# A change to a kernel

A Trainium2 kernel in Tile for eight cores. Each change is traced through the code before it is run; then its result is given, and at the end why.

## The inputs

From the reference program:

~~~python
D_MODEL = 1024
BATCH = 1
SEQ = 512
DEPTH = 1
CHUNK = 64
NORM_EPS = 1e-6
GDN_HEADS = 4
GDN_DK = 64
GDN_DV = 64
GDN_CONV = 4
DIFF_HEADS = 4
DIFF_DV = 64
DIFF_DQK = DIFF_DV // 2
Q_BLOCK = 128
SGU_GROUPS = 4
SGU_DG = 64
SGU_LEN = 128
SWA_HEADS = 4
SWA_KV_HEADS = 2
SWA_DH = 64
WINDOW = 128
WIN_CHUNKS = WINDOW // CHUNK
N_EXPERTS = 16
N_EXPERT_GROUPS = 4
EXPERTS_PER_GROUP = N_EXPERTS // N_EXPERT_GROUPS
TOP_K = 2
D_EXPERT = 512
GDN_W = GDN_HEADS * GDN_DV
DIFF_W = DIFF_HEADS * DIFF_DV
SGU_W = SGU_GROUPS * SGU_DG
SWA_W = SWA_HEADS * SWA_DH
SWA_KV_W = SWA_KV_HEADS * SWA_DH
D_MIX = GDN_W + DIFF_W + SGU_W + SWA_W
GDN_QKV = 2 * GDN_HEADS * GDN_DK + GDN_W
DIFF_QK = DIFF_HEADS * 2 * DIFF_DQK
SPLIT_SIZES = (GDN_QKV, GDN_W, GDN_HEADS, GDN_HEADS, DIFF_QK, DIFF_QK, DIFF_W, 2 * SGU_W, SWA_W, SWA_KV_W, SWA_KV_W)
D_IN = sum(SPLIT_SIZES)
kernel_name = "hybrid_parallel_heads_moe_encoder"
~~~

The reference program's inputs, by name, type and shape, before any split over the cores:

~~~text
x: bfloat16 [1, 512, 1024]
c: bfloat16 [1, 1024]
norm1: bfloat16 [1, 1024]
norm2: bfloat16 [1, 1024]
w_ada: bfloat16 [1, 1024, 6144]
b_ada: bfloat16 [1, 6144]
w_in: bfloat16 [1, 1024, 2824]
b_in: bfloat16 [1, 2824]
w_out: bfloat16 [1, 1024, 1024]
b_out: bfloat16 [1, 1024]
conv_w: bfloat16 [1, 4, 768]
a_log: bfloat16 [1, 4]
dt_bias: bfloat16 [1, 4]
gdn_norm: bfloat16 [1, 64]
lam_q1: bfloat16 [1, 32]
lam_k1: bfloat16 [1, 32]
lam_q2: bfloat16 [1, 32]
lam_k2: bfloat16 [1, 32]
diff_norm: bfloat16 [1, 64]
sgu_norm: bfloat16 [1, 4, 64]
sgu_w: bfloat16 [1, 4, 128, 128]
sgu_b: bfloat16 [1, 4, 128]
sinks: bfloat16 [1, 4]
router_w: bfloat16 [1024, 16]
router_b: bfloat16 [16]
w_gate: bfloat16 [1, 16, 1024, 512]
w_up: bfloat16 [1, 16, 1024, 512]
w_down: bfloat16 [1, 16, 512, 1024]
final_norm: bfloat16 [1024]
~~~

## The kernel

This version passes the check below. Parts that the changes do not touch are left out, as marked.

~~~python
import numpy as np
import ml_dtypes
import concourse.bass as bass
import concourse.tile as tile
from concourse import mybir
F = mybir.dt.float32
B = mybir.dt.bfloat16
ALU = mybir.AluOpType
AF = mybir.ActivationFunctionType
AX = mybir.AxisListType
RG = [list(range(8))]
EPS = 1e-6
NEG = -1.0e30
DBG = None
def dbg(name, ap):
    if DBG is not None:
        DBG(name, ap)
def input_shard_spec():
    r = ("core_a", "core_b", "hbm")
    return {
        "c": (None, r),
        "w_ada": (None, r, None),
        "w_gate": (None, r, None, None),
        "w_up": (None, r, None, None),
        "w_down": (None, r, None, None),
    }
def _common_consts():
    i = np.arange(128)
    a, b = i[:, None], i[None, :]
    same = lambda n: (a // n) == (b // n)
    tabs = [
        a == b,
        (a <= b) & same(64),
        same(64),
        (a < b) & same(64),
        same(16),
        same(32) & ~same(16),
        same(64) & ~same(32),
        (a // 32 == b // 32) & (a % 16 == b % 16),
        ((b // 16) % 2 == 0) & (a == a),
        ((b // 16) % 2 == 1) & (a == a),
    ]
    return np.concatenate([t.astype(np.float32) for t in tabs], axis=1)
def _core_consts():
    out = np.zeros((8, 128, 768), np.float32)
    p = np.arange(128)[:, None].astype(np.float64)
    for r in range(8):
# ... lines 48 to 58 left out
        out[r, :, 512:] = bw
    return out
def kernel(tc, ins, outs):
    nc = tc.nc
    V, S, G, T, Q = nc.vector, nc.scalar, nc.gpsimd, nc.tensor, nc.sync
    out = outs[0]
    pid = nc.partition_id()
    why = "derived from the core index, which is in range(8)"
    def rng(v, n):
        return nc.s_assert_within(v, 0, n, skip_runtime_bounds_check_because=why)
    h = rng(pid >> 1, 3)
    par = rng(pid & 1, 1)
    ctab = nc.inline_tensor(_common_consts().astype(ml_dtypes.bfloat16), name="ctab")
    ktab = nc.inline_tensor(_core_consts().reshape(8 * 128, 768), name="ktab")
    dtab = nc.inline_tensor(
        np.broadcast_to(np.concatenate([16.0 - np.arange(16), 4.0 - np.arange(4)])[None], (128, 20)).astype(np.float32),
        name="dtab")
    import contextlib
    with contextlib.ExitStack() as st:
        P0 = st.enter_context(tc.sbuf_pool(name="p0", bufs=1))
        def t0(shape, dt, name):
            return P0.tile(shape, dt, name=name)
        cT = t0([128, 1], B, "cT")
        Q.dma_start(out=cT[:], in_=ins["c"][0, :].rearrange("(p o) -> p o", o=1))
        wada = t0([128, 6144], B, "wada")
        wa = ins["w_ada"][0]
        Q.dma_start(out=wada[:, 0:2048], in_=wa[:, 0:2048])
        cb = t0([128, 10 * 128], B, "cb")
        S.dma_start(out=cb[:, 0:128], in_=ctab[:, 0:128])
        xt = t0([128, 4, 1024], B, "xt")
        xv = ins["x"][0].rearrange("(t p) d -> p t d", p=128)
        for t in range(4):
            (S if t % 2 == 0 else Q).dma_start(out=xt[:, t, :], in_=xv[:, t, :])
        vec = t0([72, 128], B, "vec")
        G.dma_start(out=vec[0:48, :], in_=ins["b_ada"][0].rearrange("(r p) -> r p", p=128))
        G.dma_start(out=vec[48:56, :], in_=ins["norm1"][0].rearrange("(r p) -> r p", p=128))
        W = t0([128, 8, 392], B, "W")
        wv = ins["w_in"][0].rearrange("(k p) c -> p k c", p=128)
        h2 = rng(pid >> 2, 1)
        par_kv = par * (64 * h2 - 64 * h)
        segs = [
            (256 + 64 * h) + par * (1032 - 256),
            (512 + 64 * h) + par * (2312 - 512),
            (0 + 64 * h) + par * (1288 - 0),
            (768 + 64 * h) + par * (2568 - 768) + par_kv,
            (1800 + 64 * h) + par * (1544 - 1800),
            (2056 + 64 * h) + par * (2696 - 2056) + par_kv,
        ]
        segs = [rng(v, 2824 - 64) for v in segs]
        for s in range(6):
            (Q if s % 2 == 0 else S).dma_start(out=W[:, :, s * 64:(s + 1) * 64], in_=wv[:, :, bass.ds(segs[s], 64)])
        wab = ins["w_in"][0][:, 1024:1032].rearrange("(k p) (two four) -> p k two four", p=128, two=2)
        for j in range(2):
            G.dma_start(out=W[:, :, 384 + j:385 + j], in_=wab[:, :, j, bass.ds(h, 1)])
        vh = t0([16, 128], B, "vh")
        G.memset(vh[:], 0.0)
        cw = ins["conv_w"][0]
        G.dma_start(out=vh[0:4, 0:64], in_=cw[:, bass.ds(256 + 64 * h, 64)])
        G.dma_start(out=vh[0:4, 64:128], in_=cw[:, bass.ds(512 + 64 * h, 64)])
        G.dma_start(out=vh[4:8, 0:64], in_=cw[:, bass.ds(64 * h, 64)])
        for s in range(6):
            G.dma_start(out=vh[8 + s // 2:9 + s // 2, (s % 2) * 64:(s % 2) * 64 + 64], in_=ins["b_in"][0:1, bass.ds(segs[s], 64)])
        G.dma_start(out=vh[11:12, 0:64], in_=ins["gdn_norm"][0:1, :])
        G.dma_start(out=vh[11:12, 64:128], in_=ins["sgu_norm"][0, bass.ds(h, 1), :])
        G.dma_start(out=vh[12:13, 0:64], in_=ins["diff_norm"][0:1, :])
        G.dma_start(out=cb[:, 128:], in_=ctab[:, 128:])
        bc1 = t0([128, 5], B, "bc1")
        bab = ins["b_in"][:, 1024:1032].rearrange("o (two four) -> o two four", two=2)
        G.dma_start(out=bc1[:, 0:1], in_=ins["a_log"][0:1, bass.ds(h, 1)].to_broadcast([128, 1]))
        G.dma_start(out=bc1[:, 1:2], in_=ins["dt_bias"][0:1, bass.ds(h, 1)].to_broadcast([128, 1]))
        G.dma_start(out=bc1[:, 2:3], in_=ins["sinks"][0:1, bass.ds(h, 1)].to_broadcast([128, 1]))
        G.dma_start(out=bc1[:, 3:4], in_=bab[:, 0, bass.ds(h, 1)].to_broadcast([128, 1]))
        G.dma_start(out=bc1[:, 4:5], in_=bab[:, 1, bass.ds(h, 1)].to_broadcast([128, 1]))
        lamv = t0([128, 4, 32], B, "lamv")
        for i, n in enumerate(["lam_q1", "lam_k1", "lam_q2", "lam_k2"]):
            G.dma_start(out=lamv[:, i, :], in_=ins[n][0:1, :].to_broadcast([128, 32]))
        sgw = t0([128, 128], B, "sgw")
        G.dma_start(out=sgw[:], in_=ins["sgu_w"][0, bass.ds(h, 1), :, :].rearrange("o i j -> (o i) j"))
        sgb = t0([64, 128], B, "sgb")
        G.dma_start(out=sgb[:], in_=ins["sgu_b"][0, bass.ds(h, 1), :].to_broadcast([64, 128]))
        kt = t0([128, 768], F, "kt")
        Q.dma_start(out=kt[:], in_=ktab[bass.ds(pid * 128, 128), :])
        Q.dma_start(out=wada[:, 2048:], in_=wa[:, 2048:])
        G.dma_start(out=vec[56:64, :], in_=ins["norm2"][0].rearrange("(r p) -> r p", p=128))
        G.dma_start(out=vec[64:72, :], in_=ins["b_out"][0].rearrange("(r p) -> r p", p=128))
        xo = t0([64, 1024], B, "xo")
        G.dma_start(out=xo[:], in_=ins["x"][0, bass.ds(pid * 64, 64), :])
        rw = t0([128, 8, 16], B, "rw")
        G.dma_start(out=rw[:], in_=ins["router_w"].rearrange("(k p) e -> p k e", p=128))
        rb = t0([64, 16], B, "rb")
        G.dma_start(out=rb[:], in_=ins["router_b"].rearrange("(o e) -> o e", o=1).to_broadcast([64, 16]))
        dt_ = t0([128, 20], F, "dt_")
        G.dma_start(out=dt_[:], in_=dtab[:, :])
        fn = t0([128, 512], B, "fn")
        fnv = ins["final_norm"].rearrange("(ch o c) -> ch o c", ch=2, o=1)
        for j in range(4):
            for ch in range(2):
                q0 = j * 32 + ch * 16
                G.dma_start(out=fn[q0:q0 + 16, :], in_=fnv[ch].to_broadcast([16, 512]))
        wout = t0([128, 4, 2, 1024], B, "wout")
        wo = ins["w_out"][0].rearrange("(two par h p) c -> two p h par c", two=2, par=2, h=4)
        for two in range(2):
            for pp in range(2):
                Q.dma_start(out=wout[two * 64:(two + 1) * 64, :, pp, :], in_=wo[two][:, :, pp, :])
        wg = t0([128, 2, 8, 512], B, "wg")
        wu = t0([128, 2, 8, 512], B, "wu")
        wd = t0([128, 2, 4, 1024], B, "wd")
        for e in range(2):
            Q.dma_start(out=wg[:, e], in_=ins["w_gate"][0, e].rearrange("(k p) f -> p k f", p=128))
            Q.dma_start(out=wu[:, e], in_=ins["w_up"][0, e].rearrange("(k p) f -> p k f", p=128))
        for e in range(2):
            Q.dma_start(out=wd[:, e], in_=ins["w_down"][0, e].rearrange("(m p) c -> p m c", p=128))
        identb = cb[:, 0:128]
        cf = t0([128, 10 * 128], F, "cf")
        G.tensor_copy(cf[:, 0:128], cb[:, 0:128])
        G.tensor_copy(cf[:, 128:], cb[:, 128:])
        ident, tri, blk64, strict, bd16, e32, e64, pairM, ch0, ch1 = [cf[:, i * 128:(i + 1) * 128] for i in range(10)]
        ones = t0([128, 128], F, "ones")
        G.memset(ones[:], 1.0)
        epst = t0([128, 1], F, "epst")
        G.memset(epst[:], EPS)
        one1 = t0([128, 1], F, "one1")
        G.memset(one1[:], 1.0)
        mod = t0([128, 48], F, "mod")
        rstd4 = t0([128, 4], F, "rstd4")
        om = t0([128, 8, 2, 64], B, "om")
        with contextlib.ExitStack() as st1:
            P1 = st1.enter_context(tc.sbuf_pool(name="p1", bufs=1))
            PW = st1.enter_context(tc.psum_pool(name="pw", bufs=7))
            PS = st1.enter_context(tc.psum_pool(name="ps", bufs=1))
            def pw(shape=(128, 512), dt=F, name="w"):
                return PW.tile(list(shape), dt, name=name, tag="w")
            def t1(shape, dt, name):
                return P1.tile(shape, dt, name=name)
            small = PS.tile([128, 512], F, name="small")
# ... lines 194 to 203 left out
            V.tensor_copy(snd1[:], pa[:, 0:32])
            with tc.collective(replica_groups=RG, shared_outs=[rec1[:]], sems=1) as cc:
                (rs,) = cc.sems
                inc = cc.remote_dma_broadcast_einops(rec1[:], snd1[:], remote_sem=rs, repeat="R p f -> S p R f")
                cc.wait_inc(rs, inc, acquire=[rec1[:]])
            vps = pw((128, 512), B, name="vps")
            T.transpose(vps[:, 0:72], vec[:], identb[0:72, 0:72])
            vecT = t1([128, 72], F, "vecT")
            V.tensor_copy(vecT[:, 0:56], vps[:, 0:56])
            T.transpose(vps[:, 80:96], vh[:], identb[0:16, 0:16])
            vhT = t1([128, 16], F, "vhT")
            V.tensor_copy(vhT[:], vps[:, 80:96])
            ssq = t1([128, 4], F, "ssq")
            junk = t1([128, 1024], F, "junk")
            for t in range(4):
                S.activation(junk[:], xt[:, t, :], AF.Square, accum_out=ssq[:, t:t + 1])
            nc.scalar.preload_act_table_set("natural_log_exp_and_others")
            lnr = t1([128, 4], F, "lnr")
            S.activation(lnr[:], ssq[:], AF.Ln, scale=1.0 / 1024, bias=epst[:])
            S.activation(rstd4[:], lnr[:], AF.Exp, scale=-0.5)
            dg = t1([128, 4, 128], F, "dg")
            for t in range(4):
                V.tensor_scalar(dg[:, t, :], ident, rstd4[:, t:t + 1], None, ALU.mult)
# ... lines 227 to 249 left out
            for k in range(8):
                S.activation(Whi[:, k, 0:386], W[:, k, 0:386], AF.Copy, scale=A1[:, k:k + 1])
                V.scalar_tensor_tensor(Wlo[:, k, 0:386], W[:, k, 0:386], A1[:, k:k + 1], Whi[:, k, 0:386], ALU.mult, ALU.subtract)
            pZ = [pw(name=f"pz{i}") for i in range(3)]
            for k in range(8):
                for i in (2, 0, 1):
                    for src in (Whi, Wlo):
                        T.matmul(pZ[i][:], src[:, k, i * 128:(i + 1) * 128], xT[:, k, :],
                                 start=(k == 0 and src is Whi), stop=(k == 7 and src is Wlo))
            for i in range(3):
                for k in range(8):
                    T.matmul(small[:, 2 * i:2 * i + 2], W[:, k, i * 128:(i + 1) * 128], s1[:, k, :], start=(k == 0), stop=(k == 7))
            for k in range(8):
                for j in range(2):
                    T.matmul(small[:, 8:10], s1[:, k, j:j + 1].to_broadcast([128, 128]), W[:, k, 384:386],
                             start=(k == 0 and j == 0), stop=(k == 7 and j == 1))
            for t in range(4):
                for k in range(8):
                    for src in (Whi, Wlo):
                        T.matmul(small[:, 16 + 2 * t:18 + 2 * t], xT[:, k, t * 128:(t + 1) * 128], src[:, k, 384:386],
                                 start=(k == 0 and src is Whi), stop=(k == 7 and src is Wlo))
            cst = t1([128, 4], F, "cst")
            V.tensor_reduce(cst[:, 0:3], small[:, 0:6].rearrange("p (i two) -> p i two", two=2), AX.X, ALU.add)
            V.tensor_tensor(cst[:, 0:3], cst[:, 0:3], vhT[:, 8:11], ALU.add)
            with tc.If(par == 0) as cmp:
                _even(tc, nc, locals())
            with cmp.Else():
                _odd(tc, nc, locals())
            snd2 = t1([128, 64], F, "snd2")
            rec2 = t1([128, 8, 64], F, "rec2")
            pa2 = pw(name="pa2")
            for m in range(32):
                T.matmul(pa2[:, 2 * m:2 * m + 2], wada[:, 2048 + m * 128:2048 + (m + 1) * 128], chl[:], start=True, stop=True)
            V.tensor_copy(snd2[:], pa2[:, 0:64])
            with tc.collective(replica_groups=RG, shared_outs=[rec2[:]], sems=1) as cc:
                (rs,) = cc.sems
                inc = cc.remote_dma_broadcast_einops(rec2[:], snd2[:], remote_sem=rs, repeat="R p f -> S p R f")
                cc.wait_inc(rs, inc, acquire=[rec2[:]])
            vps2 = pw((128, 512), B, name="vps2")
            T.transpose(vps2[:, 0:72], vec[:], identb[0:72, 0:72])
            vecU = t0([128, 72], F, "vecU")
            V.tensor_copy(vecU[:], vps2[:, 0:72])
            V.tensor_reduce(mod[:, 16:48], rec2[:].rearrange("p r (m two) -> p m r two", two=2), AX.XY, ALU.add)
            V.tensor_tensor(mod[:, 16:48], mod[:, 16:48], vecU[:, 16:48], ALU.add)
        dbg("mod", mod[:])
        dbg("om", om[:])
        _tail(tc, nc, locals())
def _split(nc, om, r0, src):
    V, S = nc.vector, nc.scalar
    sv = src.rearrange("p (s t) -> p s t", s=8)
    S.copy(om[r0:r0 + 64, :, 0, :], sv)
    V.tensor_tensor(om[r0:r0 + 64, :, 1, :], sv, om[r0:r0 + 64, :, 0, :], ALU.subtract)
def _even(tc, nc, L):
    V, S, G, T = nc.vector, nc.scalar, nc.gpsimd, nc.tensor
    pw, pZ, rbc, cst, small, vhT, bc1 = (L[n] for n in ("pw", "pZ", "rbc", "cst", "small", "vhT", "bc1"))
    ident, identb, tri, blk64, strict, bd16, e32, e64 = (L[n] for n in ("ident", "identb", "tri", "blk64", "strict", "bd16", "e32", "e64"))
    epst, om, rstd4 = L["epst"], L["om"], L["rstd4"]
    with tc.sbuf_pool(name="pe", bufs=1) as PE_:
        slots = {}
# ... lines 309 to 312 left out
        def t(shape, name, dt=F):
            return PE_.tile(list(shape), dt, name=name, tag=slots.get(name, name))
# ... lines 315 to 338 left out
        sg = t((64, 512), "sg")
# ... lines 340 to 343 left out
        nps = pw()
        T.matmul(nps[:], blk64, sqt[:], start=True, stop=True)
        zab = t((128, 4, 2), "zab")
        cab = t((128, 2), "cab")
        V.tensor_tensor(cab[:], small[:, 8:10], bc1[:, 3:5], ALU.add)
        V.tensor_tensor(zab[:], small[:, 16:24].rearrange("p (t j) -> p t j", j=2), rstd4[:].unsqueeze(2).to_broadcast([128, 4, 2]), ALU.mult)
        V.tensor_tensor(zab[:], zab[:], cab[:].unsqueeze(1).to_broadcast([128, 4, 2]), ALU.add)
        aa = t((128, 4), "aa")
        V.tensor_scalar(aa[:], zab[:, :, 0], bc1[:, 1:2], None, ALU.add)
        nab = t((128, 4), "nab")
        V.scalar_tensor_tensor(nab[:], aa[:], -1.0, aa[:], ALU.mult, ALU.min)
        nc.scalar.preload_act_table_set("natural_log_exp_and_others")
        rn = t((128, 512), "rn")
        S.activation(rn[:], nps[:], AF.Ln, bias=epst[:])
        S.activation(rn[:], rn[:], AF.Exp, scale=-0.5)
        sp = t((128, 4), "sp")
# ... lines 360 to 390 left out
        DT = t((128, 512), "DT")
# ... lines 392 to 394 left out
        MS = t((128, 512), "MS")
        G.tensor_tensor(v4(MS[:]), v4(DT[:]), bc4(strict), ALU.mult)
        MI = t((128, 512), "MI")
# ... lines 398 to 405 left out
        KK = pw()
        for i in range(4):
            T.matmul(KK[:, i * 128:(i + 1) * 128], kv[0:64, i * 128:(i + 1) * 128], kv[0:64, i * 128:(i + 1) * 128], start=True, stop=True)
        KQ = pw()
        for i in range(4):
            T.matmul(KQ[:, i * 128:(i + 1) * 128], kv[0:64, i * 128:(i + 1) * 128], q[:, i * 128:(i + 1) * 128], start=True, stop=True)
        NT = t((128, 512), "NT")
# ... lines 413 to 415 left out
        AT = t((128, 512), "AT")
# ... lines 417 to 419 left out
        R = t((128, 4, 128), "R")
# ... lines 421 to 425 left out
        V.tensor_tensor(ktl[:], tkv[:, :, 0:64], b64(et[:]), ALU.mult)
        def mm4(lhsT, rhs, name):
            ps = pw(name=name)
            for i in range(4):
                s_ = slice(i * 128, (i + 1) * 128)
                T.matmul(ps[:, s_], lhsT[:, s_], rhs[:, s_], start=True, stop=True)
            return ps
        def tr4(src, name):
            ps = pw(name=name)
            for i in range(4):
                s_ = slice(i * 128, (i + 1) * 128)
                T.transpose(ps[:, s_], src[:, s_], ident)
            return ps
        def sb(ps, name, eng):
            o = t((128, 512), name)
            if eng is S:
                S.copy(o[:], ps[:])
            else:
                eng.tensor_copy(o[:], ps[:])
            return o
        def addp(ps, y, name):
            o = t((128, 512), name)
            V.tensor_tensor(o[:], ps[:], y[:], ALU.add)
            return o
        BT = t((128, 512), "BT")
        G.tensor_tensor(v4(BT[:]), v4(NT[:]), bc4(bd16), ALU.mult)
        ET = t((128, 512), "ET")
# ... lines 453 to 469 left out
        Z = sb(mm4(E3, Y4, "zz"), "Z", V)
# ... lines 471 to 474 left out
        UW = addp(mm4(Y5, V1, "u1"), UW0, "UW")
# ... lines 476 to 512 left out
        orr = t((64, 512), "orr")
        S.activation(orr[:], ops_[0:64, :], AF.Ln, scale=1.0 / 64, bias=epst[0:64, :])
        S.activation(orr[:], orr[:], AF.Exp, scale=-0.5)
        oF = t((64, 512), "oF")
        V.tensor_tensor(oF[:], po[0:64, :], orr[:], ALU.mult)
        V.scalar_tensor_tensor(oF[:], oF[:], vhT[0:64, 11:12], sg[:], ALU.mult, ALU.mult)
        dbg("oF", oF[:])
        _split(nc, om, 0, oF[:])
        gt = pw(name="gt")
        for i in range(4):
# ... lines 523 to 538 left out
        for i in range(4):
            T.matmul(mx[0:64, i * 128:(i + 1) * 128], vs[:, i, :], wT[:], start=True, stop=True)
        oc = t((64, 512), "oc")
        sgn = t((64, 1), "sgn")
        V.tensor_copy(sgn[:], vhT[64:128, 11:12])
        V.scalar_tensor_tensor(v4(oc[:]), v4(mx[0:64, :]), sgn[:], L["sgb"][:].unsqueeze(1).to_broadcast([64, 4, 128]), ALU.mult, ALU.add)
        G.tensor_tensor(oc[:], oc[:], g2[0:64, :], ALU.mult)
        dbg("oc", oc[:])
        _split(nc, om, 64, oc[:])
def _odd(tc, nc, L):
    V, S, G, T = nc.vector, nc.scalar, nc.gpsimd, nc.tensor
    pw, pZ, rbc, cst, vhT, bc1, kt = (L[n] for n in ("pw", "pZ", "rbc", "cst", "vhT", "bc1", "kt"))
    ident, blk64, epst, om, lamv = (L[n] for n in ("ident", "blk64", "epst", "om", "lamv"))
    with tc.sbuf_pool(name="po", bufs=1) as PO, tc.sbuf_pool(name="pob", bufs=3) as POB:
        def t(shape, name, dt=F):
            return PO.tile(list(shape), dt, name=name)
# ... lines 555 to 565 left out
        VV = t((128, 4, 128), "VV")
# ... lines 567 to 580 left out
        for i in (3, 2, 1, 0):
# ... lines 582 to 584 left out
            for m in range(2):
                ps = pw(name="sc")
                T.matmul(ps[:, 0:n], zq[32 * m:32 * m + 32, qs], zk[32 * m:32 * m + 32, 0:n], start=True, stop=True)
                s_ = POB.tile([128, 512], F, name=f"s{m}")
                V.scalar_tensor_tensor(s_[:, 0:n], ps[:, 0:n], 32 ** -0.5, kt[:, 512 - n:512], ALU.mult, ALU.add)
                nm = POB.tile([128, 1], F, name=f"nm{m}")
                V.tensor_reduce(nm[:], s_[:, 0:n], AX.X, ALU.max, negate=True)
                sm = POB.tile([128, 1], F, name=f"sm{m}")
# ... lines 593 to 602 left out
            pT = POB.tile([128, 512], F, name="pT")
# ... lines 604 to 610 left out
            s_ = POB.tile([128, 256], F, name="sws")
            V.scalar_tensor_tensor(s_[:, 0:n2], ps[:, 0:n2], 0.125, kt[:, 768 - n2:768], ALU.mult, ALU.add)
            nm = POB.tile([128, 1], F, name="nmw")
            V.tensor_reduce(nm[:], s_[:, 0:n2], AX.X, ALU.max)
            V.tensor_scalar(nm[:], nm[:], snk[:], -1.0, ALU.max, ALU.mult)
            sm = POB.tile([128, 2], F, name="smw")
# ... lines 617 to 624 left out
            pT = POB.tile([128, 256], F, name="pTw")
# ... lines 626 to 630 left out
        ops_ = pw(name="dops")
        T.matmul(ops_[0:64, :], blk64[0:64, 0:64], osq[:], start=True, stop=True)
        nc.scalar.preload_act_table_set("natural_log_exp_and_others")
        orr = t((64, 512), "dorr")
        S.activation(orr[:], ops_[0:64, :], AF.Ln, scale=1.0 / 64, bias=epst[0:64, :])
        S.activation(orr[:], orr[:], AF.Exp, scale=-0.5)
        dn = t((64, 1), "dn")
        V.tensor_scalar(dn[:], vhT[0:64, 12:13], 0.8, None, ALU.mult)
        oF = t((64, 512), "doF")
        V.scalar_tensor_tensor(oF[:], pod[0:64, :], dn[:], orr[:], ALU.mult, ALU.mult)
        _split(nc, om, 0, oF[:])
        oW = t((64, 512), "oW")
        V.tensor_copy(oW[:], pow_[0:64, :])
        _split(nc, om, 64, oW[:])
def _tail(tc, nc, L):
    import contextlib
    V, S, G, T, Q = nc.vector, nc.scalar, nc.gpsimd, nc.tensor, nc.sync
    om, mod, vecU, ident, identb, ones, epst, xo = (L[n] for n in ("om", "mod", "vecU", "ident", "identb", "ones", "epst", "xo"))
    wout, wg, wu, wd, rw, rb, dt_, fn, pairM, ch0, ch1 = (L[n] for n in ("wout", "wg", "wu", "wd", "rw", "rb", "dt_", "fn", "pairM", "ch0", "ch1"))
    out = L["out"]
    with contextlib.ExitStack() as st:
        P2 = st.enter_context(tc.sbuf_pool(name="p2", bufs=1))
        PW = st.enter_context(tc.psum_pool(name="pw2", bufs=7))
        PSm = st.enter_context(tc.psum_pool(name="psm2", bufs=1))
        def t(shape, name, dt=F):
            return P2.tile(list(shape), dt, name=name)
        def pw(shape=(128, 512), dt=F, name="w"):
            return PW.tile(list(shape), dt, name=name, tag="w")
# ... lines 659 to 692 left out
        for k in range(8):
            T.matmul(rp[:, 0:64], ones[:], sq[:, k, :], start=(k == 0), stop=(k == 7))
        r2 = t((128, 64), "r2")
        nc.scalar.preload_act_table_set("natural_log_exp_and_others")
        S.activation(r2[:], rp[:, 0:64], AF.Ln, scale=1.0 / 1024, bias=epst[:])
        S.activation(r2[:], r2[:], AF.Exp, scale=-0.5)
        hx = t((128, 8, 64), "hx")
        V.tensor_tensor(hx[:], x1[:], r2[:].unsqueeze(1).to_broadcast([128, 8, 64]), ALU.mult)
        V.tensor_tensor(hx[:], hx[:], bk(A2[:]), ALU.mult)
        V.tensor_tensor(hx[:], hx[:], bk(mod[:, 24:32]), ALU.add)
# ... lines 703 to 730 left out
        V.tensor_tensor(gs[:], gs[:], lo[:, :, 1], ALU.max)
        def onehot(src, n, desc, name):
            m = t((64, 1), name + "m")
            V.tensor_reduce(m[:], src, AX.X, ALU.max)
            w = t((64, n), name + "w")
            V.scalar_tensor_tensor(w[:], src, m[:], desc, ALU.is_equal, ALU.mult)
            V.tensor_reduce(m[:], w[:], AX.X, ALU.max)
            V.tensor_scalar(w[:], w[:], m[:], None, ALU.is_equal)
            return w
# ... lines 740 to 771 left out
        for kk in range(4):
            T.matmul(g2p[:, kk * 128:(kk + 1) * 128], ch0, dgs[:, kk, :], start=True, stop=False)
            T.matmul(g2p[:, kk * 128:(kk + 1) * 128], ch1, dgs[:, 4 + kk, :], start=False, stop=True)
        g2f = t((128, 512), "g2f")
        S.copy(g2f[:], g2p[:])
        ypt = t((128, 4, 1024), "ypt", B)
        hTv = hT[:].rearrange("p r (k t) -> p r k t", k=8)
        for e in range(2):
            he = t((128, 4, 512), f"he{e}", B)
            for m in range(4):
# ... lines 782 to 787 left out
                sg = P2.tile([128, 512], F, name="sgx", bufs=2)
# ... lines 789 to 820 left out
        pf = pw(name="pf")
        T.matmul(pf[:, 0:1], pairM, fs[:], start=True, stop=True)
        fr = t((128, 1), "fr")
        nc.scalar.preload_act_table_set("natural_log_exp_and_others")
        S.activation(fr[:], pf[:, 0:1], AF.Ln, scale=1.0 / 1024, bias=epst[:])
        S.activation(fr[:], fr[:], AF.Exp, scale=-0.5)
        of = t((128, 512), "of", B)
# ... lines 828 to 839 left out
~~~

## The check

Each version is built for the chip and then run in the instruction-level simulator with its race detector on. The run must end, and the outputs must be finite and agree with the reference within bounds. A version can fail by a data race, a semaphore race, a deadlock, NaN or inf, wrong values, a read of memory that it has not written, or a refusal by the build. The simulator fills memory that was never written with NaN and refuses most reads of bytes that still belong to an earlier tile. Tile gives a tile its slot at its first write; tiles of one tag take their slots in the order in which the code first writes them, while other ready work may be reordered; a deadlock over slots is found when the kernel is built.

## Change 1, to the kernel above

~~~diff
--- before.py
+++ after.py
@@ -12,17 +12,26 @@
 EPS = 1e-6
 NEG = -1.0e30
 DBG = None
+def _preln(tc, nc):
+    return lambda: tc.keep_in_program_order(nc.scalar.preload_act_table_set("natural_log_exp_and_others"))
 def dbg(name, ap):
     if DBG is not None:
         DBG(name, ap)
 def input_shard_spec():
     r = ("core_a", "core_b", "hbm")
+    q = ("core_a", "core_b")
     return {
         "c": (None, r),
         "w_ada": (None, r, None),
         "w_gate": (None, r, None, None),
         "w_up": (None, r, None, None),
         "w_down": (None, r, None, None),
+        "a_log": (None, q),
+        "dt_bias": (None, q),
+        "sinks": (None, q),
+        "sgu_norm": (None, q, None),
+        "sgu_w": (None, q, None, None),
+        "sgu_b": (None, q, None),
     }
 def _common_consts():
     i = np.arange(128)
@@ -61,6 +70,7 @@
 def kernel(tc, ins, outs):
     nc = tc.nc
     V, S, G, T, Q = nc.vector, nc.scalar, nc.gpsimd, nc.tensor, nc.sync
+    preln = _preln(tc, nc)
     out = outs[0]
     pid = nc.partition_id()
     why = "derived from the core index, which is in range(8)"
@@ -78,22 +88,6 @@
         P0 = st.enter_context(tc.sbuf_pool(name="p0", bufs=1))
         def t0(shape, dt, name):
             return P0.tile(shape, dt, name=name)
-        cT = t0([128, 1], B, "cT")
-        Q.dma_start(out=cT[:], in_=ins["c"][0, :].rearrange("(p o) -> p o", o=1))
-        wada = t0([128, 6144], B, "wada")
-        wa = ins["w_ada"][0]
-        Q.dma_start(out=wada[:, 0:2048], in_=wa[:, 0:2048])
-        cb = t0([128, 10 * 128], B, "cb")
-        S.dma_start(out=cb[:, 0:128], in_=ctab[:, 0:128])
-        xt = t0([128, 4, 1024], B, "xt")
-        xv = ins["x"][0].rearrange("(t p) d -> p t d", p=128)
-        for t in range(4):
-            (S if t % 2 == 0 else Q).dma_start(out=xt[:, t, :], in_=xv[:, t, :])
-        vec = t0([72, 128], B, "vec")
-        G.dma_start(out=vec[0:48, :], in_=ins["b_ada"][0].rearrange("(r p) -> r p", p=128))
-        G.dma_start(out=vec[48:56, :], in_=ins["norm1"][0].rearrange("(r p) -> r p", p=128))
-        W = t0([128, 8, 392], B, "W")
-        wv = ins["w_in"][0].rearrange("(k p) c -> p k c", p=128)
         h2 = rng(pid >> 2, 1)
         par_kv = par * (64 * h2 - 64 * h)
         segs = [
@@ -105,80 +99,97 @@
             (2056 + 64 * h) + par * (2696 - 2056) + par_kv,
         ]
         segs = [rng(v, 2824 - 64) for v in segs]
+        cT = t0([128, 1], B, "cT")
+        Q.dma_start(out=cT[:], in_=ins["c"][0, :].rearrange("(p o) -> p o", o=1))
+        wada = t0([128, 6144], B, "wada")
+        wa = ins["w_ada"][0]
+        Q.dma_start(out=wada[:, 0:2048], in_=wa[:, 0:2048])
+        cb = t0([128, 10 * 128], B, "cb")
+        S.dma_start(out=cb[:, 0:128], in_=ctab[:, 0:128])
+        xt = t0([128, 4, 1024], B, "xt")
+        xv = ins["x"][0].rearrange("(t p) d -> p t d", p=128)
+        vec = t0([72, 128], B, "vec")
+        G.dma_start(out=vec[0:48, :], in_=ins["b_ada"][0].rearrange("(r p) -> r p", p=128))
+        G.dma_start(out=vec[48:56, :], in_=ins["norm1"][0].rearrange("(r p) -> r p", p=128))
+        brow = t0([1, 2824], B, "brow")
+        G.dma_start(out=brow[:], in_=ins["b_in"][0:1, :])
+        cwr = t0([4, 768], B, "cwr")
+        G.dma_start(out=cwr[:], in_=ins["conv_w"][0])
+        for t in range(4):
+            (S if t % 2 == 0 else Q).dma_start(out=xt[:, t, :], in_=xv[:, t, :])
+        cT_ = cT
+        W = t0([128, 8, 392], B, "W")
+        wv = ins["w_in"][0].rearrange("(k p) c -> p k c", p=128)
+        for s in (4, 5, 0, 1, 2, 3):
+            Q.dma_start(out=W[:, :, s * 64:(s + 1) * 64], in_=wv[:, :, bass.ds(segs[s], 64)])
+        wab = t0([128, 8, 8], B, "wab")
+        G.dma_start(out=wab[:], in_=ins["w_in"][0][:, 1024:1032].rearrange("(k p) c -> p k c", p=128))
+        S.dma_start(out=cb[:, 128:], in_=ctab[:, 128:])
+        Q.dma_start(out=wada[:, 2048:], in_=wa[:, 2048:])
+        G.tensor_copy(W[:, :, 384], wab[:, :, bass.ds(h, 1)].rearrange("p k o -> p (k o)"))
+        G.tensor_copy(W[:, :, 385], wab[:, :, bass.ds(h + 4, 1)].rearrange("p k o -> p (k o)"))
+        bsel = t0([1, 392], B, "bsel")
         for s in range(6):
-            (Q if s % 2 == 0 else S).dma_start(out=W[:, :, s * 64:(s + 1) * 64], in_=wv[:, :, bass.ds(segs[s], 64)])
-        wab = ins["w_in"][0][:, 1024:1032].rearrange("(k p) (two four) -> p k two four", p=128, two=2)
+            G.tensor_copy(bsel[:, s * 64:(s + 1) * 64], brow[:, bass.ds(segs[s], 64)])
         for j in range(2):
-            G.dma_start(out=W[:, :, 384 + j:385 + j], in_=wab[:, :, j, bass.ds(h, 1)])
-        vh = t0([16, 128], B, "vh")
-        G.memset(vh[:], 0.0)
-        cw = ins["conv_w"][0]
-        G.dma_start(out=vh[0:4, 0:64], in_=cw[:, bass.ds(256 + 64 * h, 64)])
-        G.dma_start(out=vh[0:4, 64:128], in_=cw[:, bass.ds(512 + 64 * h, 64)])
-        G.dma_start(out=vh[4:8, 0:64], in_=cw[:, bass.ds(64 * h, 64)])
-        for s in range(6):
-            G.dma_start(out=vh[8 + s // 2:9 + s // 2, (s % 2) * 64:(s % 2) * 64 + 64], in_=ins["b_in"][0:1, bass.ds(segs[s], 64)])
-        G.dma_start(out=vh[11:12, 0:64], in_=ins["gdn_norm"][0:1, :])
-        G.dma_start(out=vh[11:12, 64:128], in_=ins["sgu_norm"][0, bass.ds(h, 1), :])
-        G.dma_start(out=vh[12:13, 0:64], in_=ins["diff_norm"][0:1, :])
-        G.dma_start(out=cb[:, 128:], in_=ctab[:, 128:])
-        bc1 = t0([128, 5], B, "bc1")
-        bab = ins["b_in"][:, 1024:1032].rearrange("o (two four) -> o two four", two=2)
-        G.dma_start(out=bc1[:, 0:1], in_=ins["a_log"][0:1, bass.ds(h, 1)].to_broadcast([128, 1]))
-        G.dma_start(out=bc1[:, 1:2], in_=ins["dt_bias"][0:1, bass.ds(h, 1)].to_broadcast([128, 1]))
-        G.dma_start(out=bc1[:, 2:3], in_=ins["sinks"][0:1, bass.ds(h, 1)].to_broadcast([128, 1]))
-        G.dma_start(out=bc1[:, 3:4], in_=bab[:, 0, bass.ds(h, 1)].to_broadcast([128, 1]))
-        G.dma_start(out=bc1[:, 4:5], in_=bab[:, 1, bass.ds(h, 1)].to_broadcast([128, 1]))
+            G.tensor_copy(bsel[:, 384 + j:385 + j], brow[:, bass.ds(1024 + 4 * j + h, 1)])
+        vh = t0([4, 192], B, "vh")
+        for j, o in enumerate((256, 512, 0)):
+            G.tensor_copy(vh[:, j * 64:(j + 1) * 64], cwr[:, bass.ds(o + 64 * h, 64)])
+        identb = cb[:, 0:128]
+        cf = t0([128, 10 * 128], F, "cf")
+        ident, tri, blk64, strict, bd16, e32, e64, pairM, ch0, ch1 = [cf[:, i * 128:(i + 1) * 128] for i in range(10)]
+        ones = t0([128, 128], F, "ones")
+        V.memset(ones[:], 1.0)
+        onesb = t0([1, 128], B, "onesb")
+        V.memset(onesb[:], 1.0)
+        epst = t0([128, 1], F, "epst")
+        V.memset(epst[:], EPS)
+        one1 = t0([128, 1], F, "one1")
+        V.memset(one1[:], 1.0)
+        bc1 = t0([128, 3], B, "bc1")
         lamv = t0([128, 4, 32], B, "lamv")
-        for i, n in enumerate(["lam_q1", "lam_k1", "lam_q2", "lam_k2"]):
-            G.dma_start(out=lamv[:, i, :], in_=ins[n][0:1, :].to_broadcast([128, 32]))
         sgw = t0([128, 128], B, "sgw")
-        G.dma_start(out=sgw[:], in_=ins["sgu_w"][0, bass.ds(h, 1), :, :].rearrange("o i j -> (o i) j"))
         sgb = t0([64, 128], B, "sgb")
-        G.dma_start(out=sgb[:], in_=ins["sgu_b"][0, bass.ds(h, 1), :].to_broadcast([64, 128]))
+        vn = t0([2, 128], B, "vn")
+        V.memset(vn[:], 0.0)
         kt = t0([128, 768], F, "kt")
-        Q.dma_start(out=kt[:], in_=ktab[bass.ds(pid * 128, 128), :])
-        Q.dma_start(out=wada[:, 2048:], in_=wa[:, 2048:])
-        G.dma_start(out=vec[56:64, :], in_=ins["norm2"][0].rearrange("(r p) -> r p", p=128))
-        G.dma_start(out=vec[64:72, :], in_=ins["b_out"][0].rearrange("(r p) -> r p", p=128))
         xo = t0([64, 1024], B, "xo")
-        G.dma_start(out=xo[:], in_=ins["x"][0, bass.ds(pid * 64, 64), :])
         rw = t0([128, 8, 16], B, "rw")
-        G.dma_start(out=rw[:], in_=ins["router_w"].rearrange("(k p) e -> p k e", p=128))
         rb = t0([64, 16], B, "rb")
-        G.dma_start(out=rb[:], in_=ins["router_b"].rearrange("(o e) -> o e", o=1).to_broadcast([64, 16]))
         dt_ = t0([128, 20], F, "dt_")
-        G.dma_start(out=dt_[:], in_=dtab[:, :])
-        fn = t0([128, 512], B, "fn")
-        fnv = ins["final_norm"].rearrange("(ch o c) -> ch o c", ch=2, o=1)
-        for j in range(4):
-            for ch in range(2):
-                q0 = j * 32 + ch * 16
-                G.dma_start(out=fn[q0:q0 + 16, :], in_=fnv[ch].to_broadcast([16, 512]))
+        fnr = t0([1, 1024], B, "fnr")
         wout = t0([128, 4, 2, 1024], B, "wout")
-        wo = ins["w_out"][0].rearrange("(two par h p) c -> two p h par c", two=2, par=2, h=4)
-        for two in range(2):
-            for pp in range(2):
-                Q.dma_start(out=wout[two * 64:(two + 1) * 64, :, pp, :], in_=wo[two][:, :, pp, :])
         wg = t0([128, 2, 8, 512], B, "wg")
         wu = t0([128, 2, 8, 512], B, "wu")
         wd = t0([128, 2, 4, 1024], B, "wd")
-        for e in range(2):
-            Q.dma_start(out=wg[:, e], in_=ins["w_gate"][0, e].rearrange("(k p) f -> p k f", p=128))
-            Q.dma_start(out=wu[:, e], in_=ins["w_up"][0, e].rearrange("(k p) f -> p k f", p=128))
-        for e in range(2):
-            Q.dma_start(out=wd[:, e], in_=ins["w_down"][0, e].rearrange("(m p) c -> p m c", p=128))
-        identb = cb[:, 0:128]
-        cf = t0([128, 10 * 128], F, "cf")
-        G.tensor_copy(cf[:, 0:128], cb[:, 0:128])
-        G.tensor_copy(cf[:, 128:], cb[:, 128:])
-        ident, tri, blk64, strict, bd16, e32, e64, pairM, ch0, ch1 = [cf[:, i * 128:(i + 1) * 128] for i in range(10)]
-        ones = t0([128, 128], F, "ones")
-        G.memset(ones[:], 1.0)
-        epst = t0([128, 1], F, "epst")
-        G.memset(epst[:], EPS)
-        one1 = t0([128, 1], F, "one1")
-        G.memset(one1[:], 1.0)
+        def late_loads():
+            for i, n in enumerate(("a_log", "dt_bias", "sinks")):
+                G.dma_start(out=bc1[:, i:i + 1], in_=ins[n][0:1, :].to_broadcast([128, 1]))
+            G.dma_start(out=vn[0:1, 0:64], in_=ins["gdn_norm"][0:1, :])
+            G.dma_start(out=vn[0:1, 64:128], in_=ins["sgu_norm"][0])
+            G.dma_start(out=vn[1:2, 0:64], in_=ins["diff_norm"][0:1, :])
+            Q.dma_start(out=kt[:], in_=ktab[bass.ds(pid * 128, 128), :])
+            for i, n in enumerate(["lam_q1", "lam_k1", "lam_q2", "lam_k2"]):
+                G.dma_start(out=lamv[:, i, :], in_=ins[n][0:1, :].to_broadcast([128, 32]))
+            G.dma_start(out=sgw[:], in_=ins["sgu_w"][0, 0])
+            G.dma_start(out=sgb[:], in_=ins["sgu_b"][0].to_broadcast([64, 128]))
+            G.dma_start(out=vec[56:64, :], in_=ins["norm2"][0].rearrange("(r p) -> r p", p=128))
+            G.dma_start(out=vec[64:72, :], in_=ins["b_out"][0].rearrange("(r p) -> r p", p=128))
+            G.dma_start(out=xo[:], in_=ins["x"][0, bass.ds(pid * 64, 64), :])
+            G.dma_start(out=rw[:], in_=ins["router_w"].rearrange("(k p) e -> p k e", p=128))
+            G.dma_start(out=rb[:], in_=ins["router_b"].rearrange("(o e) -> o e", o=1).to_broadcast([64, 16]))
+            G.dma_start(out=dt_[:], in_=dtab[:, :])
+            G.dma_start(out=fnr[:], in_=ins["final_norm"].rearrange("(o c) -> o c", o=1))
+            wo = ins["w_out"][0].rearrange("(two par h p) c -> two p h par c", two=2, par=2, h=4)
+            for two in range(2):
+                for pp in range(2):
+                    Q.dma_start(out=wout[two * 64:(two + 1) * 64, :, pp, :], in_=wo[two][:, :, pp, :])
+            for e in range(2):
+                Q.dma_start(out=wg[:, e], in_=ins["w_gate"][0, e].rearrange("(k p) f -> p k f", p=128))
+                Q.dma_start(out=wu[:, e], in_=ins["w_up"][0, e].rearrange("(k p) f -> p k f", p=128))
+            for e in range(2):
+                Q.dma_start(out=wd[:, e], in_=ins["w_down"][0, e].rearrange("(m p) c -> p m c", p=128))
         mod = t0([128, 48], F, "mod")
         rstd4 = t0([128, 4], F, "rstd4")
         om = t0([128, 8, 2, 64], B, "om")
@@ -206,18 +217,23 @@
                 (rs,) = cc.sems
                 inc = cc.remote_dma_broadcast_einops(rec1[:], snd1[:], remote_sem=rs, repeat="R p f -> S p R f")
                 cc.wait_inc(rs, inc, acquire=[rec1[:]])
+            G.tensor_copy(cf[:, 0:128], cb[:, 0:128])
+            late_loads()
+            G.tensor_copy(cf[:, 128:], cb[:, 128:])
             vps = pw((128, 512), B, name="vps")
-            T.transpose(vps[:, 0:72], vec[:], identb[0:72, 0:72])
-            vecT = t1([128, 72], F, "vecT")
+            T.transpose(vps[:, 0:56], vec[0:56, :], identb[0:56, 0:56])
+            vecT = t1([128, 56], F, "vecT")
             V.tensor_copy(vecT[:, 0:56], vps[:, 0:56])
-            T.transpose(vps[:, 80:96], vh[:], identb[0:16, 0:16])
-            vhT = t1([128, 16], F, "vhT")
-            V.tensor_copy(vhT[:], vps[:, 80:96])
+            vhT = t1([128, 12], F, "vhT")
+            T.transpose(vps[:, 80:84], vh[:, 0:128], identb[0:4, 0:4])
+            T.transpose(vps[0:64, 84:88], vh[:, 128:192], identb[0:4, 0:4])
+            V.tensor_copy(vhT[:, 0:4], vps[:, 80:84])
+            V.tensor_copy(vhT[0:64, 4:8], vps[0:64, 84:88])
             ssq = t1([128, 4], F, "ssq")
             junk = t1([128, 1024], F, "junk")
             for t in range(4):
                 S.activation(junk[:], xt[:, t, :], AF.Square, accum_out=ssq[:, t:t + 1])
-            nc.scalar.preload_act_table_set("natural_log_exp_and_others")
+            preln()
             lnr = t1([128, 4], F, "lnr")
             S.activation(lnr[:], ssq[:], AF.Ln, scale=1.0 / 1024, bias=epst[:])
             S.activation(rstd4[:], lnr[:], AF.Exp, scale=-0.5)
@@ -251,30 +267,30 @@
                 S.activation(Whi[:, k, 0:386], W[:, k, 0:386], AF.Copy, scale=A1[:, k:k + 1])
                 V.scalar_tensor_tensor(Wlo[:, k, 0:386], W[:, k, 0:386], A1[:, k:k + 1], Whi[:, k, 0:386], ALU.mult, ALU.subtract)
             pZ = [pw(name=f"pz{i}") for i in range(3)]
-            for k in range(8):
-                for i in (2, 0, 1):
+            for i in (2, 0, 1):
+                for k in range(8):
                     for src in (Whi, Wlo):
                         T.matmul(pZ[i][:], src[:, k, i * 128:(i + 1) * 128], xT[:, k, :],
                                  start=(k == 0 and src is Whi), stop=(k == 7 and src is Wlo))
-            for i in range(3):
-                for k in range(8):
-                    T.matmul(small[:, 2 * i:2 * i + 2], W[:, k, i * 128:(i + 1) * 128], s1[:, k, :], start=(k == 0), stop=(k == 7))
-            for k in range(8):
-                for j in range(2):
-                    T.matmul(small[:, 8:10], s1[:, k, j:j + 1].to_broadcast([128, 128]), W[:, k, 384:386],
-                             start=(k == 0 and j == 0), stop=(k == 7 and j == 1))
-            for t in range(4):
-                for k in range(8):
-                    for src in (Whi, Wlo):
-                        T.matmul(small[:, 16 + 2 * t:18 + 2 * t], xT[:, k, t * 128:(t + 1) * 128], src[:, k, 384:386],
-                                 start=(k == 0 and src is Whi), stop=(k == 7 and src is Wlo))
+                if i == 2:
+                    for ii in (2, 0, 1):
+                        for k in range(8):
+                            T.matmul(small[:, 2 * ii:2 * ii + 2], W[:, k, ii * 128:(ii + 1) * 128], s1[:, k, :],
+                                     start=(ii == 2 and k == 0), stop=False, skip_group_check=True)
+                        T.matmul(small[:, 2 * ii:2 * ii + 1], bsel[:, ii * 128:(ii + 1) * 128], onesb[:, 0:1],
+                                 start=False, stop=True, skip_group_check=True)
+                    for k in range(8):
+                        for j in range(2):
+                            T.matmul(small[:, 8:10], s1[:, k, j:j + 1].to_broadcast([128, 128]), W[:, k, 384:386],
+                                     start=False, stop=False, skip_group_check=True)
+                    T.matmul(small[:, 8:10], onesb[:], bsel[:, 384:386], start=False, stop=True, skip_group_check=True)
+                    for t in range(4):
+                        for k in range(8):
+                            for src in (Whi, Wlo):
+                                T.matmul(small[:, 16 + 2 * t:18 + 2 * t], xT[:, k, t * 128:(t + 1) * 128], src[:, k, 384:386],
+                                         start=False, stop=(k == 7 and src is Wlo), skip_group_check=True)
             cst = t1([128, 4], F, "cst")
             V.tensor_reduce(cst[:, 0:3], small[:, 0:6].rearrange("p (i two) -> p i two", two=2), AX.X, ALU.add)
-            V.tensor_tensor(cst[:, 0:3], cst[:, 0:3], vhT[:, 8:11], ALU.add)
-            with tc.If(par == 0) as cmp:
-                _even(tc, nc, locals())
-            with cmp.Else():
-                _odd(tc, nc, locals())
             snd2 = t1([128, 64], F, "snd2")
             rec2 = t1([128, 8, 64], F, "rec2")
             pa2 = pw(name="pa2")
@@ -289,8 +305,14 @@
             T.transpose(vps2[:, 0:72], vec[:], identb[0:72, 0:72])
             vecU = t0([128, 72], F, "vecU")
             V.tensor_copy(vecU[:], vps2[:, 0:72])
+            T.transpose(vps2[:, 80:82], vn[:], identb[0:2, 0:2])
+            V.tensor_copy(vhT[:, 8:10], vps2[:, 80:82])
             V.tensor_reduce(mod[:, 16:48], rec2[:].rearrange("p r (m two) -> p m r two", two=2), AX.XY, ALU.add)
             V.tensor_tensor(mod[:, 16:48], mod[:, 16:48], vecU[:, 16:48], ALU.add)
+            with tc.If(par == 0) as cmp:
+                _even(tc, nc, locals())
+            with cmp.Else():
+                _odd(tc, nc, locals())
         dbg("mod", mod[:])
         dbg("om", om[:])
         _tail(tc, nc, locals())
@@ -301,6 +323,7 @@
     V.tensor_tensor(om[r0:r0 + 64, :, 1, :], sv, om[r0:r0 + 64, :, 0, :], ALU.subtract)
 def _even(tc, nc, L):
     V, S, G, T = nc.vector, nc.scalar, nc.gpsimd, nc.tensor
+    preln = _preln(tc, nc)
     pw, pZ, rbc, cst, small, vhT, bc1 = (L[n] for n in ("pw", "pZ", "rbc", "cst", "small", "vhT", "bc1"))
     ident, identb, tri, blk64, strict, bd16, e32, e64 = (L[n] for n in ("ident", "identb", "tri", "blk64", "strict", "bd16", "e32", "e64"))
     epst, om, rstd4 = L["epst"], L["om"], L["rstd4"]
@@ -345,14 +368,14 @@
         T.matmul(nps[:], blk64, sqt[:], start=True, stop=True)
         zab = t((128, 4, 2), "zab")
         cab = t((128, 2), "cab")
-        V.tensor_tensor(cab[:], small[:, 8:10], bc1[:, 3:5], ALU.add)
+        V.tensor_copy(cab[:], small[:, 8:10])
         V.tensor_tensor(zab[:], small[:, 16:24].rearrange("p (t j) -> p t j", j=2), rstd4[:].unsqueeze(2).to_broadcast([128, 4, 2]), ALU.mult)
         V.tensor_tensor(zab[:], zab[:], cab[:].unsqueeze(1).to_broadcast([128, 4, 2]), ALU.add)
         aa = t((128, 4), "aa")
         V.tensor_scalar(aa[:], zab[:, :, 0], bc1[:, 1:2], None, ALU.add)
         nab = t((128, 4), "nab")
         V.scalar_tensor_tensor(nab[:], aa[:], -1.0, aa[:], ALU.mult, ALU.min)
-        nc.scalar.preload_act_table_set("natural_log_exp_and_others")
+        preln()
         rn = t((128, 512), "rn")
         S.activation(rn[:], nps[:], AF.Ln, bias=epst[:])
         S.activation(rn[:], rn[:], AF.Exp, scale=-0.5)
@@ -515,7 +538,7 @@
         S.activation(orr[:], orr[:], AF.Exp, scale=-0.5)
         oF = t((64, 512), "oF")
         V.tensor_tensor(oF[:], po[0:64, :], orr[:], ALU.mult)
-        V.scalar_tensor_tensor(oF[:], oF[:], vhT[0:64, 11:12], sg[:], ALU.mult, ALU.mult)
+        V.scalar_tensor_tensor(oF[:], oF[:], vhT[0:64, 8:9], sg[:], ALU.mult, ALU.mult)
         dbg("oF", oF[:])
         _split(nc, om, 0, oF[:])
         gt = pw(name="gt")
@@ -540,13 +563,14 @@
             T.matmul(mx[0:64, i * 128:(i + 1) * 128], vs[:, i, :], wT[:], start=True, stop=True)
         oc = t((64, 512), "oc")
         sgn = t((64, 1), "sgn")
-        V.tensor_copy(sgn[:], vhT[64:128, 11:12])
+        V.tensor_copy(sgn[:], vhT[64:128, 8:9])
         V.scalar_tensor_tensor(v4(oc[:]), v4(mx[0:64, :]), sgn[:], L["sgb"][:].unsqueeze(1).to_broadcast([64, 4, 128]), ALU.mult, ALU.add)
         G.tensor_tensor(oc[:], oc[:], g2[0:64, :], ALU.mult)
         dbg("oc", oc[:])
         _split(nc, om, 64, oc[:])
 def _odd(tc, nc, L):
     V, S, G, T = nc.vector, nc.scalar, nc.gpsimd, nc.tensor
+    preln = _preln(tc, nc)
     pw, pZ, rbc, cst, vhT, bc1, kt = (L[n] for n in ("pw", "pZ", "rbc", "cst", "vhT", "bc1", "kt"))
     ident, blk64, epst, om, lamv = (L[n] for n in ("ident", "blk64", "epst", "om", "lamv"))
     with tc.sbuf_pool(name="po", bufs=1) as PO, tc.sbuf_pool(name="pob", bufs=3) as POB:
@@ -630,12 +654,12 @@
         S.activation(osq[:], pod[0:64, :], AF.Square)
         ops_ = pw(name="dops")
         T.matmul(ops_[0:64, :], blk64[0:64, 0:64], osq[:], start=True, stop=True)
-        nc.scalar.preload_act_table_set("natural_log_exp_and_others")
+        preln()
         orr = t((64, 512), "dorr")
         S.activation(orr[:], ops_[0:64, :], AF.Ln, scale=1.0 / 64, bias=epst[0:64, :])
         S.activation(orr[:], orr[:], AF.Exp, scale=-0.5)
         dn = t((64, 1), "dn")
-        V.tensor_scalar(dn[:], vhT[0:64, 12:13], 0.8, None, ALU.mult)
+        V.tensor_scalar(dn[:], vhT[0:64, 9:10], 0.8, None, ALU.mult)
         oF = t((64, 512), "doF")
         V.scalar_tensor_tensor(oF[:], pod[0:64, :], dn[:], orr[:], ALU.mult, ALU.mult)
         _split(nc, om, 0, oF[:])
@@ -645,8 +669,9 @@
 def _tail(tc, nc, L):
     import contextlib
     V, S, G, T, Q = nc.vector, nc.scalar, nc.gpsimd, nc.tensor, nc.sync
+    preln = _preln(tc, nc)
     om, mod, vecU, ident, identb, ones, epst, xo = (L[n] for n in ("om", "mod", "vecU", "ident", "identb", "ones", "epst", "xo"))
-    wout, wg, wu, wd, rw, rb, dt_, fn, pairM, ch0, ch1 = (L[n] for n in ("wout", "wg", "wu", "wd", "rw", "rb", "dt_", "fn", "pairM", "ch0", "ch1"))
+    wout, wg, wu, wd, rw, rb, dt_, fnr, pairM, ch0, ch1 = (L[n] for n in ("wout", "wg", "wu", "wd", "rw", "rb", "dt_", "fnr", "pairM", "ch0", "ch1"))
     out = L["out"]
     with contextlib.ExitStack() as st:
         P2 = st.enter_context(tc.sbuf_pool(name="p2", bufs=1))
@@ -693,7 +718,7 @@
         for k in range(8):
             T.matmul(rp[:, 0:64], ones[:], sq[:, k, :], start=(k == 0), stop=(k == 7))
         r2 = t((128, 64), "r2")
-        nc.scalar.preload_act_table_set("natural_log_exp_and_others")
+        preln()
         S.activation(r2[:], rp[:, 0:64], AF.Ln, scale=1.0 / 1024, bias=epst[:])
         S.activation(r2[:], r2[:], AF.Exp, scale=-0.5)
         hx = t((128, 8, 64), "hx")
@@ -774,6 +799,11 @@
             T.matmul(g2p[:, kk * 128:(kk + 1) * 128], ch1, dgs[:, 4 + kk, :], start=False, stop=True)
         g2f = t((128, 512), "g2f")
         S.copy(g2f[:], g2p[:])
+        fnp = pw(name="fnp")
+        for i, m in enumerate((8, 9)):
+            T.matmul(fnp[:], L["cb"][0:1, m * 128:(m + 1) * 128], fnr[:, i * 512:(i + 1) * 512], start=(i == 0), stop=(i == 1))
+        fn = t((128, 512), "fn")
+        S.copy(fn[:], fnp[:])
         ypt = t((128, 4, 1024), "ypt", B)
         hTv = hT[:].rearrange("p r (k t) -> p r k t", k=8)
         for e in range(2):
@@ -821,7 +851,7 @@
         pf = pw(name="pf")
         T.matmul(pf[:, 0:1], pairM, fs[:], start=True, stop=True)
         fr = t((128, 1), "fr")
-        nc.scalar.preload_act_table_set("natural_log_exp_and_others")
+        preln()
         S.activation(fr[:], pf[:, 0:1], AF.Ln, scale=1.0 / 1024, bias=epst[:])
         S.activation(fr[:], fr[:], AF.Exp, scale=-0.5)
         of = t((128, 512), "of", B)
~~~

### Trace

1. The hunks in order.
 - `_preln` wraps the table preload in `tc.keep_in_program_order`.
 - `input_shard_spec` shards six head-indexed inputs over `("core_a", "core_b")`.
 - The loads are reordered. New tiles are `brow`, `cwr`, `wab`, `bsel`, `onesb`, `vn`, `fnr`. `vh` becomes [4,192] and `bc1` becomes [128,3].
 - `late_loads()` and the `cf` casts move behind collective 1.
 - `vecT` and `vhT` shrink, and the transposes into `vps` change.
 - The `pZ` loops are swapped, and the `small` matmuls become one bank-wide group with bias rows.
 - The bias add on `cst` goes. The If/Else moves behind collective 2. `vhT[:, 8:10]` comes from `vn`.
 - `cab` becomes a copy. Columns 11 and 12 of `vhT` become 8 and 9.
 - `fn` is now built in the tail through PSUM tile `fnp`.

2. Shards. Does each core get its own head? `r` names three axes for eight cores. If each has two values and `hbm` varies fastest, dropping `hbm` leaves four shards indexed by `pid >> 1`, which is `h`. `a_log`, `dt_bias` and `sinks` then have shape [1,1], so `[0:1, :].to_broadcast([128, 1])` fits. `sgu_w[0, 0]` is [128,128], `sgu_b[0]` is [1,128], and `sgu_norm[0]` is [1,64] for `vn[0:1, 64:128]`. Shapes agree. The axis order is not printed and remains a small risk.

3. Dynamic reads on GpSimd. `segs` is bounded by 2760, and 2760+64 = 2824, the width of `brow`. The conv reads end at 512+192+64 = 768, the width of `cwr`. `h + 4` spans 4 to 7 in eight columns. `1024 + 4*j + h` spans 1024 to 1031. The operands are all SBUF, so the rule that GpSimd cannot touch PSUM is kept. Both sides of the `W[:, :, 384]` copy are [128,8], with source step 8; the merged `o` axis has size one. Each source is a DMA-written tile recorded before the copy, so Tile adds the wait, including between Pool instructions.

4. Conv weights. The loop gives `vh` columns 0:64 from 256+64h, 64:128 from 512+64h, and 128:192 from 64h. The first transpose writes `vps[:, 80:84]`, [128,4]; the second writes `vps[0:64, 84:88]`, [64,4]. The old layout put offset 256 at partitions 0:64 and 512 at 64:128 of columns 0:4, and q at partitions 0:64 of columns 4:8. It is the same layout. Old partitions 64:128 of columns 4:8 held zeros and are now never written. Does a reader touch them? The conv lines are left out. The q head has 64 rows, but the hidden slice cannot be confirmed.

5. `small`, first trips. At `ii=2, k=0` the matmul on columns 4:6 has `start=True`. The Trainium skill's PSUM page says it clears the bits of the whole 2 KiB bank over the written quadrants; M=128 covers all four. Trips k=1..7 add. The bias matmul has lhsT `bsel[:, 256:384]` [1,128] and rhs `onesb[:, 0:1]` [1,1], and adds on column 4. At `ii=0, k=0`, columns 0:2 have clear bits and overwrite, then add through k=7, with bias on column 0. `ii=1` repeats this on columns 2:4. Columns 8:10 overwrite at k=0, j=0 and take 15 additions, then `onesb` [1,128] against `bsel[:, 384:386]` adds the bias on all partitions. Columns 16:24 overwrite once per t, then add; the last trip is t=3, k=7, Wlo on 22:24. No other start occurs in this group, and the columns are disjoint.

6. Could a `start=False` matmul be placed before the clearing one? Columns differ, so overlap by address would not order them. Tile keeps two TensorE accesses to one bank in queue order, and the Trainium skill's TensorE page says matmuls complete in program order. The clear remains first.

7. Do K=1 and K=128 matmuls into one bank collide as row tiles? The PSUM page's warning concerns different row tiles of one tiling mode. Here the small tile starts at row 0 and the others fill the array; no second row tile of a mode exists. No collision follows from the stated rule.

8. Bias values. Old `vhT[:, 8+i]` held segments 2i and 2i+1 on the partition halves. `bsel[i*128:(i+1)*128]` holds the same 128 values. `cst` sums columns 2i and 2i+1, and only the even one received the bias, so it counts once. `cab` copies sum plus bias; `bsel` 384 and 385 are 1024+h and 1028+h, matching old `bab`. No double count.

9. Moved first reads. `ident` is needed first in printed code at `dg`, after `G.tensor_copy(cf[:, 0:128], ...)`. The first `vec` transpose reads only rows 0:56, loaded early. `vec[:]` in `vps2` follows `late_loads`. `ones`, `epst` and `one1` are memset by V earlier. Lines 194-203 are left out; they lie before the `cf` casts, and a `cf` read there would be too early, but printed work there concerns `pa` and `snd1`.

10. `vn`. The memset covers [2,128]. DMAs fill gdn and sgu norms in row 0, and diff norm in row 1, columns 0:64. The transpose gives two columns, an even count starting at byte 160, so aligned words. `_even` reads column 8 on both halves; `_odd` reads column 9 on 0:64. Both reads follow the write now that the If is last.

11. Collective 2 before the If. Its inputs are `wada` and `chl`, neither made in a branch. `rec2` and `snd2` keep shape and pool, with a one-semaphore wait acquiring `rec2`. With three `pZ` live, `pa2` and `vps2` fit seven slots and are drained by V copies before the branches. No slot cycle appears. `small` is read in `_even` with no writer added between.

12. `fn`. Row 0 of table 8 is 1 where (q//16) is even, table 9 where odd. lhsT [1,128] against `fnr` [1,512] gives a [128,512] fp32 bank with start then stop. Partitions j*32+ch*16 receive half `ch`, as the old DMAs did. ScalarE may read PSUM. `fn` is now fp32; the consumer in 828-839 is left out, and the values are unchanged.

13. Space. P0 gains about 5648 + 1536 + 784 + 2048 + 900 bytes, less 1024 for `fn`, near 10 KiB. Hidden tiles prevent a total. The Trainium skill gives about 208 KiB usable; the shared tags in `_even` suggest some pressure, so a refusal is not excluded.

14. `keep_in_program_order` takes the preload's result. Its semantics are not printed. Fixing a ScalarE load in program order adds only forward edges, and each set's functions follow it as before.

15. Weighing. No printed line yields a fault. The riskiest new access is the `start=False` family in `small`, closed by `start=(ii == 2 and k == 0)` clearing the whole bank first in TensorE order. Residual doubts are the space total, the shard axis order and unseen readers of `vhT`. The forecast is a pass.

Verdict before the run: it passes the check (chance of passing: 77 in 100).

### Result

The version passed the check.

## Why change 1 passed

A near version produced NaN or inf:

~~~text
concourse.bass_interp.WorkerFailure: Worker process crashed during simulation: 1 (exit code 1), 2 (exit code 1), 3 (exit code 1), 4 (exit code 1), 5 (exit code 1), 6 (exit code 1), 7 (exit code 1), 8 (exit code 1)
Worker 1 raised bass_rust.NonfiniteError: vps2_553 has 64 nan elements, 25%
(The other workers' errors are in this exception's `raised`, and on stderr.)
~~~

From that version to this one:

~~~diff
--- before.py
+++ after.py
@@ -153,4 +153,5 @@
         sgb = t0([64, 128], B, "sgb")
         vn = t0([2, 128], B, "vn")
+        V.memset(vn[:], 0.0)
         kt = t0([128, 768], F, "kt")
         xo = t0([64, 1024], B, "xo")
~~~

The delicate place is the unwritten corner of `vn = t0([2, 128], B, "vn")`. Two loads fill row 0, `vn[0:1, 0:64]` and `vn[0:1, 64:128]`. Row 1 gets only `vn[1:2, 0:64]` from `diff_norm`, so its columns 64:128 have no other writer. Yet `T.transpose(vps2[:, 80:82], vn[:], identb[0:2, 0:2])` reads all 2 × 128 elements. `V.memset(vn[:], 0.0)` writes the whole tile first, and Tile orders the overlapping loads after it.

The near version differs only by that line. Its message, `vps2_553 has 64 nan elements, 25%`, fits exactly: row 1, columns 64:128, lands in PSUM column 81 on partitions 64 to 127, which is 64 of the transpose's 256 outputs. Beyond the whole-column copy into `vhT[:, 8:10]`, the printed readers never use that corner: `_odd` takes `vhT[0:64, 9:10]`, and `_even` takes column 8. The check still stops at the non-finite transpose output.

The deciding rule is the checker's stated NaN fill of unwritten memory, confirmed by the message. In the earlier kernel `G.memset(vh[:], 0.0)` protected the same gap beside `diff_norm`.

On a chip. No chip run of this version is shown, and a pass in the simulator leaves that open.

The trace in hindsight. The forecast was right. Step 10 decided it: it lists the memset over [2,128] and the loads that leave the end of row 1 to it. It does not say that this corner has no other writer, and step 15 ranks the `small` group as riskiest instead; the near run points to `vn`.

Step 13 is false in "+ 900 bytes": the remaining P0 growth is `wab` 128, `onesb` 256, `vn` 256 and `vh` 128, less 4 for `bc1`, so 764 before padding. The total, 9756 bytes after removing `fn`, still fits "near 10 KiB".

The pass shows only that the order of the `small` matmuls built here gave right values.

Steps 2, 4, 9, 12, 13 and 14 rested partly on left-out lines or a guess. The pass settles, for the checker, the space, the shard order and the unseen `vhT` readers.

To carry over. When small vectors are repacked into one tile that is transposed whole, count the elements that each load writes and check that a memset covers every gap, even one whose transposed values have no later reader beyond a whole-column copy.
